# A change to a kernel

A Trainium2 kernel in raw Bass. Each change is traced through the code before it is run; then its result is given, and at the end why.

## The inputs

From the reference program:

~~~python
D_MODEL = 1024
BATCH = 1
SEQ = 256
DEPTH = 1
DEC_BATCH = 1
DEC_SEQ = 2048
PAST_LEN = 256
GRID_W = 64
N_HEADS_A = 8
HEAD_DIM = 64
W_A = N_HEADS_A * HEAD_DIM
W_B = 512
CONV_K = 31
CONV_PAD = CONV_K // 2
WIN_R_MAX = 8
WIN_C = 16
EPS = 1e-6
PROJ_SPLITS = (W_A, 2 * W_A, 3 * W_A, 4 * W_A, 4 * W_A + 2 * W_B, 4 * W_A + 3 * W_B)
D_IN = 4 * W_A + 3 * W_B + 2 * D_MODEL
kernel_name = "gated_natten_conformer_prefix_diffusion"
_drawn_inputs = setup_inputs
def setup_inputs(seed: int = 0) -> dict:
    key = jax.random.key(seed)
    ks = jax.random.split(key, 20)
    n = jax.random.normal
    f32 = jnp.float32
    return {
        "x_prompt": n(ks[0], (BATCH, SEQ, D_MODEL), f32),
        "x_sample": n(ks[1], (DEC_BATCH, DEC_SEQ, D_MODEL), f32),
        "cache_k": n(ks[2], (DEC_BATCH, DEPTH, PAST_LEN, N_HEADS_A, HEAD_DIM), f32),
        "cache_v": n(ks[3], (DEC_BATCH, DEPTH, PAST_LEN, N_HEADS_A, HEAD_DIM), f32),
        "c": n(ks[4], (DEC_BATCH, D_MODEL), f32),
        "c_ctx": n(ks[5], (D_MODEL,), f32),
        "rms_g": 1.0 + 0.1 * n(ks[6], (DEPTH, D_MODEL), f32),
        "w_ada": 0.5 * D_MODEL ** -0.5 * n(ks[7], (DEPTH, D_MODEL, 3 * D_MODEL), f32),
        "b_ada": 0.01 * n(ks[8], (DEPTH, 3 * D_MODEL), f32),
        "w_in": D_MODEL ** -0.5 * n(ks[9], (DEPTH, D_MODEL, D_IN), f32),
        "b_in": 0.01 * n(ks[10], (DEPTH, D_IN), f32),
        "rel_bias": 0.1 * n(ks[11], (DEPTH, N_HEADS_A, 2 * WIN_R_MAX - 1, 2 * WIN_C - 1), f32),
        "dw_w": CONV_K ** -0.5 * n(ks[12], (DEPTH, CONV_K, W_B), f32),
        "dw_b": 0.01 * n(ks[13], (DEPTH, W_B), f32),
        "ln_g": 1.0 + 0.1 * n(ks[14], (DEPTH, W_B), f32),
        "ln_b": 0.01 * n(ks[15], (DEPTH, W_B), f32),
        "w_proj_a": W_A ** -0.5 * n(ks[16], (DEPTH, W_A, D_MODEL), f32),
        "w_proj_b": W_B ** -0.5 * n(ks[17], (DEPTH, W_B, D_MODEL), f32),
        "w_out": D_MODEL ** -0.5 * n(ks[18], (DEPTH, D_MODEL, D_MODEL), f32),
        "final_g": 1.0 + 0.1 * n(ks[19], (D_MODEL,), f32),
    }
def setup_inputs(seed=0):
    import zlib
    import numpy as np
    out = dict(_drawn_inputs(seed))
    spreads = {}
    factors = {'cache_k': 8.0,
     'cache_v': 7.398,
     'b_ada': 4.474,
     'b_in': 6.309,
     'rel_bias': 64.0,
     'dw_b': 8.0,
     'ln_g': 7.644,
     'ln_b': 64.0}
    for name, (base, spread) in spreads.items():
        noise = np.random.default_rng([zlib.crc32(name.encode()), seed]).standard_normal(out[name].shape)
        drawn = base * np.exp(spread * noise) if base else spread * noise
        out[name] = __import__('jax').numpy.asarray(drawn.astype(out[name].dtype))
    for name, factor in factors.items():
        out[name] = (out[name] * factor).astype(out[name].dtype)
    return out
~~~

## The kernel

This version passes the check below. Parts that the changes do not touch are left out, as marked.

~~~python
from contextlib import ExitStack
import numpy as np
import concourse.bass as bass
from concourse import mybir
F32 = mybir.dt.float32
F32R = mybir.dt.float32r
BF16 = mybir.dt.bfloat16
ALU = mybir.AluOpType
ACT = mybir.ActivationFunctionType
AX_X = mybir.AxisListType.X
ds = bass.ds
P = 128
D = 1024
KC = D // P
LAT, CTX = 2048, 256
TOK = LAT + CTX
HEADS, DH = 8, 64
WA = WB = 512
TAPS, PAD = 31, 15
# ... lines 20 to 28 left out
R_BIN, R_DWB, R_LNG, R_LNB, R_RMS, R_BADA, R_C = 0, 44, 48, 52, 56, 64, 88
R_END = R_C + 2 * KC
CHUNKS = [(0, 512), (512, 512), (1024, 512), (1536, 512), (LAT, CTX)]
PREP = [0, 1, 2, 4, 3]
STEPS = [(c, k) for c in PREP for k in range(KC)]
TURNED_BY = list(range(4, 20)) + [21, 23, 24, 26, 28, 30, 31, 32] + list(range(33, 41))
GROUP_A = GROUP_B = None
HT_W = 8
UW = PAD + LAT + PAD + CTX + PAD
# ... lines 38 to 43 stand in the diff
    z = [("z", c + P * i) for c in (ZA0, ZB0) for i in range(4)]
    g = [("g", G0 + P * i) for i in range(16)]
    glu = [(("gate", GB0 + P * i), ("glu", GA0 + P * i)) for i in range(4)]
# ... lines 47 to 51 left out
def unit_list(blocks):
    units = [(blocks[n][0], n, c) for c in PREP[:4] for n in range(3)]
    units += [(blocks[n][0], n, 3) for n in range(3)]
    n = 3
    while n < len(blocks) - 3:
# ... lines 57 to 72 left out
def modulation(nc, io, cst, hT_hi, hT_lo):
# ... lines 74 to 126 left out
    taps_at, at = {}, 0
# ... lines 128 to 150 left out
    io.gate = nc.dram_tensor("gate_rows_dram", (2, D), F32, kind="Internal").ap()
    io.q_hi, io.q_lo = (nc.dram_tensor(f"q_{h}_rows", (WA, TOK), F32, kind="Internal").ap() for h in ("hi", "lo"))
    io.k_hi, io.k_lo = (nc.dram_tensor(f"k_{h}_rows", (WA, KW), F32, kind="Internal").ap() for h in ("hi", "lo"))
    io.mem = mem = nc.sbuf_base - 2 * KC * HT_W * 4 - 4 * D
    used = [0]
    def put(name, shape, dtype=F32, at=None):
        size = int(np.prod(shape[1:])) * 4
        if at is None:
            at = used[0]
            used[0] = (at + size + 31) // 32 * 32
        return nc.alloc_sbuf_tensor_at(name, shape, dtype, offset=mem + at), at
    io.stack = ctx = ExitStack()
    sem = lambda n: ctx.enter_context(nc.semaphore(n))
    h_hi, h_lo, hi_at, lo_at = {}, {}, {}, {}
    for c, (_, w) in enumerate(CHUNKS):
        h_hi[c], hi_at[c] = put(f"h_hi{c}", [P, KC, w], F32R)
        h_lo[c], lo_at[c] = put(f"h_lo{c}", [P, KC, w], F32R)
    w_hi, _ = put("w_hi", [P, 3, KC, P], F32R)
    w_lo, _ = put("w_lo", [P, 3, KC, P], F32R)
    raw, _ = put("w_raw", [P, 2, KC, P])
    ostg, out_at = put("out_stage", [P, 3, 512])
    ohi, _ = put("out_hi", [P, 3, 512], F32R, at=out_at)
    hf, hf_at = put("h_f32", [P, 3, 512])
    olo, _ = put("out_lo", [P, 3, 512], F32R, at=hf_at)
    silu_c, _ = put("silu_c", [P, 2 * KC])
    ssum, _ = put("ssum", [P, 18])
    tmp, _ = put("rms_tmp", [P, 4])
    rstd, _ = put("rstd", [P, 18])
    half, _ = put("minus_half", [P, 4])
    scale1, _ = put("scale1", [P, KC, 2], at=out_at + 1024)
    bias1, _ = put("scale_bias1", [P, KC], at=out_at + 1024 + 64)
    ones, _ = put("ones_col", [P, 1])
    u_buf, u_at = put("glu_out", [P, UW])
    acc, acc_at = put("conv_acc", [P, 2, 776])
    vbias, _ = put("v_bias", [P, WA])
    square = nc.alloc_sbuf_tensor_at("square", [P, D], BF16, offset=mem + u_at + 16384)
    rows, _ = put("param_rows", [P, P], at=out_at)
    c_rows, _ = put("cond_rows", [2 * KC, P], at=out_at + 512)
    taps, _ = put("tap_rows", [P, P], at=out_at + 1536)
# ... lines 190 to 196 stand in the diff
    gacc, _ = put("gate_acc", [P, 2, 256], at=acc_at)
    grow, _ = put("gate_row", [1, 2, 256], at=acc_at + 2048)
    gbias, _ = put("gate_bias", [1, 2, 256], at=acc_at + 4096)
# ... lines 200 to 209 stand in the diff
    half_set, ones_set, sq_done, rms_done, xn_done = sem("half_set"), sem("ones_set"), sem("sq_done"), sem("rms_done"), sem("xn_done")
    tr_done, hf_done, hi_done, lo_done = sem("tr_done"), sem("hf_done"), sem("h_hi_done"), sem("h_lo_done")
    w_in, w_hid, w_lod = [sem("w_in0"), sem("w_in1")], sem("w_hi_done"), sem("w_lo_done")
    mm, ev_act, ev_dve = sem("unit_mm"), sem("evac_act"), sem("evac_dve")
    out_d, conv_d = [sem(f"out_dma{s}") for s in range(3)], [sem("conv_dma0"), sem("conv_dma1")]
    u_pad, tap_done = sem("u_pad"), sem("tap_done")
    gacc_done, gmm_done, grow_done, grow_out = sem("gate_acc_done"), sem("gate_mm"), sem("gate_row_done"), sem("gate_row_out")
    gchain = sem("gate_chain")
    low_d, ck_in, full_done = [sem(f"low_dma{s}") for s in range(3)], sem("ck_in"), sem("k_full")
# ... lines 219 to 231 left out
    def load_w(sp, n):
        if n >= 2:
            sp.wait_ge(w_lod, n - 1)
        col = blocks[n][1]
        sp.dma_start(raw[:, n % 2], io.w_in[:, col:col + P].rearrange("(c p) n -> p c n", p=P)).then_inc(w_in[n % 2], 16)
# ... lines 237 to 244 stand in the diff
                sp.dma_start(wada[i][:, h], io.w_ada[:, col:col + 256].rearrange("(c p) n -> p c n", p=P)
                             ).then_inc(ada_in[i], 16)
        def load_gate(g):
# ... lines 248 to 252 left out
            sp.dma_start(wgate[:], io.w_ada[:, col:col + 256].rearrange("(c p) n -> p c n", p=P)).then_inc(gate_in, 16)
            sp.dma_start(gbias[:, g % 2], io.b_ada[col:col + 256].unsqueeze(0)).then_inc(gb_in[g % 2], 16)
        def store_gate(g):
            sp.wait_ge(grow_done, g + 1)
            sp.dma_start(io.gate[:, 256 * g:256 * g + 256].unsqueeze(0), grow[:]).then_inc(grow_out, 16)
        for r, a in ((0, io.c_ctx), (KC, io.c)):
# ... lines 259 to 270 stand in the diff
        pad3 = table_pad[:].rearrange("h (r c) -> h r c", c=BW_C)
        sp.dma_start(pad3[:, 4:19, 8:39], io.rel_bias).then_inc(tab_in, 16)
        load_w(sp, 3)
        sp.wait_ge(tr_done, 8)
        load_x(2)
        load_x(3)
        sp.wait_ge(tab_in, 16)
        for c in range(QC):
            sp.dma_start(io.table[:, c], table_pad[:, QC - 1 - c:QC - 1 - c + ST]).then_inc(tab_out, 16)
        load_w(sp, 4)
        sp.wait_ge(tr_done, 16)
        load_x(4)
        for u, (kind, n, c) in enumerate(units):
            if u in stores:
                s = slot_of[u]
                wait_evicted(sp, u)
                if kind in split_kinds:
                    row = blocks[n][1] - (Q0 if kind == "q" else K0)
                    at, w = (TOK, CTX) if kind == "ck" else CHUNKS[c]
# ... lines 290 to 312 left out
            if (n, c) == (2, 3):
                sp.wait_ge(tr_done, len(STEPS))
                load_gate(0)
                sp.dma_start(vbias[:], io.b_in[V0:V0 + WA].partition_broadcast(P)).then_inc(vb_in, 16)
# ... lines 317 to 325 left out
            for b, w in conv_stores.get(u, ()):
                j = 3 * b + w
                sp.wait_ge(tap_done, TAPS * (j + 1))
# ... lines 329 to 346 left out
    def za_stored(sp):
        for s in range(3):
            sp.wait_ge(out_d[s], za_out[s])
    def front_pool(pool):
# ... lines 351 to 360 stand in the diff
            pool.tensor_scalar(tmp[:, 0:w], ssum[:, t], 1.0 / D, EPS, ALU.mult, ALU.add).then_inc(rms_done, 1)
            pool.wait_ge(rms_done, 2 * j + 1)
            pool.tensor_tensor(rstd[:, t], tmp[:, 0:w], half[:, 0:w], ALU.pow).then_inc(rms_done, 1)
    def front_act(act, first_exponents):
        for r, a, n in ((R_BIN, io.b_in, 44), (R_DWB, io.dw_b, 4), (R_LNG, io.ln_g, 4), (R_LNB, io.ln_b, 4),
                        (R_RMS, io.rms_g, 8), (R_BADA, io.b_ada, 24)):
            act.dma_start(rows[r:r + n, :], a.rearrange("(r p) -> r p", p=P)).then_inc(rows_in, 16)
# ... lines 368 to 377 stand in the diff
                               accum_out=ssum[:, 4 * c + t:4 * c + t + 1]).then_inc(sq_done, 1)
                sq[0] += 1
        def high(n):
# ... lines 381 to 384 left out
            act.activation(w_hi[:, n % 3], raw[:, n % 2], ACT.Copy, scale=scale).then_inc(w_hid, 1)
        def modulate(s):
            c, k = STEPS[s]
            w, g = CHUNKS[c][1], 0 if c == 4 else 1
            if s < KC and s % 2 == 0:
                act.wait_ge(mod_done, 3 * (s // 2) + 3)
            act.wait_ge(tr_done, s + 1)
            if s >= 3:
                act.wait_ge(lo_done, s - 2)
            act.activation(hf[:, s % 3, 0:w], psX[:, s % 3, 0:w], ACT.Identity,
                           bias=cst.shift[:, k, g:g + 1], scale=cst.scale[:, k, g:g + 1]).then_inc(hf_done, 1)
        def evict(u):
# ... lines 397 to 400 left out
            w = CTX if kind in ("sk", "ck") else CHUNKS[c][1]
            func = {"z": ACT.Silu, "g": ACT.Sigmoid, "gate": ACT.Sigmoid}.get(kind, ACT.Identity)
            act.wait_ge(mm, u + 1)
            if kind == "gate":
# ... lines 405 to 410 left out
                act.activation(hf[:, i % 3, 0:w], ps[:, u % 4, 0:w], func, bias=bias_of(kind, col)).then_inc(ev_act, 1)
# ... lines 412 to 415 left out
            src = ps[:, u % 4, 0:w]
            if kind == "ck":
                act.activation(ohi[:, s, 0:w], src, ACT.Copy).then_inc(ev_act, 1)
            elif kind == "sk":
                act.activation(ostg[:, s, 0:w], src, ACT.Copy).then_inc(ev_act, 1)
            elif kind == "q" and c < 4:
                act.activation(grouped(ohi[:, s]), tile_order(src), func, bias=bias_of(kind, col)).then_inc(ev_act, 1)
            elif kind in ("q", "k"):
                if kind == "k" and c == 4:
                    act.activation(ostg[:, s, CTX:2 * CTX], src, func, bias=bias_of(kind, col)).then_inc(full_done, 1)
# ... lines 426 to 442 stand in the diff
            if i == 8:
                squares(2)
            if i == 15:
                squares(4)
            if i == 18:
                squares(3)
# ... lines 449 to 452 left out
        for u in range(12, len(units)):
            if u == len(units) - 2:
                first_exponents()
            evict(u)
            for n in done_after.get(u, ()):
# ... lines 458 to 471 stand in the diff
        dve.tensor_copy(cst.taps[:], ps_taps).then_inc(cols_out, 1)
# ... lines 473 to 482 stand in the diff
            dve.wait_ge(w_hid, n + 1)
            scale = -DH ** -0.5 if blocks[n][0] == "q" else 1.0
            dve.scalar_tensor_tensor(w_lo[:, n % 3], raw[:, n % 2], scale, w_hi[:, n % 3].bitcast(F32), ALU.mult,
                                     ALU.subtract).then_inc(w_lod, 1)
        def coefficients(i):
            dve.wait_ge(ada_mm, i + 1)
            if i == 0:
                dve.wait_ge(cols_out, 4)
            k = slice(2 * i, 2 * i + 2)
            wide = lambda a: a.unsqueeze(2).to_broadcast([P, 2, 2])
            dve.tensor_tensor(scale1[:, k], ps_ada[i % 2][:, 1], wide(bias1[:, k]), ALU.add
                              ).then_inc(mod_done, 1)
            dve.tensor_tensor(cst.shift[:, k], ps_ada[i % 2][:, 0],
                              wide(cst.cols[:, R_BADA + 2 * i:R_BADA + 2 * i + 2]), ALU.add).then_inc(mod_done, 1)
            dve.wait_ge(mod_done, 3 * i + 1)
            dve.tensor_tensor(cst.scale[:, k], scale1[:, k], wide(cst.cols[:, R_RMS + 2 * i:R_RMS + 2 * i + 2]),
                              ALU.mult).then_inc(mod_done, 1)
        def split(s):
            c, k = STEPS[s]
            w = CHUNKS[c][1]
            dve.wait_ge(hf_done, s + 1)
            if c == 4 and k == 0:
                dve.wait_ge(tab_out, 16 * QC)
            dve.tensor_copy(h_hi[c][:, k], hf[:, s % 3, 0:w]).then_inc(hi_done, 1)
            dve.wait_ge(hi_done, s + 1)
# ... lines 508 to 540 stand in the diff
            if g:
                dve.wait_ge(gmm_done, g)
            for kc in range(KC):
                for e in range(2):
                    by = silu_c[:, e * KC + kc:e * KC + kc + 1]
                    if kc == 0:
                        op = dve.tensor_scalar(gacc[:, e], wgate[:, kc], by, None, ALU.mult)
                    else:
                        dve.wait_ge(gchain, 14 * g + 2 * (kc - 1) + e + 1)
                        op = dve.scalar_tensor_tensor(gacc[:, e], wgate[:, kc], by, gacc[:, e], ALU.mult, ALU.add)
                    op.then_inc(gchain if kc < KC - 1 else gacc_done, 1)
        def gate_bias(g):
            dve.wait_ge(gmm_done, g + 1)
            dve.wait_ge(gb_in[g % 2], 16 * (g // 2) + 16)
            if g:
                dve.wait_ge(grow_out, 16 * g)
            dve.tensor_tensor(grow[:], psG[0:1].rearrange("p (e n) -> p e n", e=2),
                              gbias[:, g % 2].unsqueeze(1).to_broadcast([1, 2, 256]), ALU.add).then_inc(grow_done, 1)
        for u in range(12, len(units)):
            kind, n, c = units[u]
            col = blocks[n][1]
            if kind == "v":
                if n == 7 and c == 0:
                    dve.wait_ge(vb_in, 16)
# ... lines 565 to 569 left out
                dve.tensor_tensor(ostg[:, s, 256 * (c % 2):256 * (c % 2) + 256], ps[:, u % 4, 0:256],
                                  vbias[:, vcol], ALU.add).then_inc(ev_dve, 1)
# ... lines 572 to 589 left out
            if kind == "glu":
# ... lines 591 to 593 left out
                if c == 0 and b:
                    dve.wait_ge(tap_done, 3 * TAPS * b)
# ... lines 596 to 599 left out
                dve.scalar_tensor_tensor(u_buf[:, at:at + w], ps[:, u % 4, 0:w], cst.cols[:, col // P:col // P + 1],
                                         hf[:, sigs[u] % 3, 0:w], ALU.add, ALU.mult).then_inc(ev_dve, 1)
# ... lines 602 to 616 left out
            if u in taps_at:
                b, first, count = taps_at[u]
                for i in range(first, first + count):
                    w, k = divmod(i, TAPS)
                    j = 3 * b + w
                    src, dst = u_buf[:, CW * w + k:CW * w + k + CW], acc[:, j % 2, 0:CW]
                    tap = cst.taps[:, 4 * k + b:4 * k + b + 1]
                    if i == 0:
                        dve.wait_ge(ev_dve, on_dve[glu_last[b]])
                    if k == 0:
# ... lines 627 to 630 left out
                        op = dve.tensor_scalar(dst, src, tap, cst.cols[:, R_DWB + b:R_DWB + b + 1], ALU.mult, ALU.add)
                    else:
                        dve.wait_ge(tap_done, TAPS * j + k)
                        op = dve.scalar_tensor_tensor(dst, src, tap, dst, ALU.mult, ALU.add)
                    op.then_inc(tap_done, 1)
    def front_pe(pe, first_scores):
# ... lines 637 to 659 stand in the diff
            if k == 0:
                pe.wait_ge(xn_done, sum(CHUNKS[e][1] // P for e in PREP[:PREP.index(c) + 1]))
            if s >= 3:
                pe.wait_ge(hf_done, s - 2)
            for t in range(CHUNKS[c][1] // P):
                tr = pe.transpose(psX[:, s % 3, P * t:P * t + P], xs[c][:, t, P * k:P * k + P], cst.ident[:])
            tr.then_inc(tr_done, 1)
# ... lines 667 to 672 left out
        def products(u, k):
            kind, n, c = units[u]
            s = n % 3
            first, last = k == 0, k == KC - 1
            if kind == "v":
                e, at = (4, P * c - LAT) if P * c >= LAT else (c // 4, P * (c % 4))
                tok = slice(at, at + P)
                out = ps[:, u % 4, 0:256].rearrange("p (b n) -> p b n", b=2)
                pair = slice(s, s + 2)
                pe.matmul(out, h_hi[e][:, k, tok], w_hi[:, pair, k], start=first, stop=False)
                pe.matmul(out, h_hi[e][:, k, tok], w_lo[:, pair, k], start=False, stop=False)
                op = pe.matmul(out, h_lo[e][:, k, tok], w_hi[:, pair, k], start=False, stop=last)
            else:
                out = ps[:, u % 4, 0:CHUNKS[c][1]]
                pe.matmul(out, w_hi[:, s, k], h_hi[c][:, k], start=first, stop=False)
                pe.matmul(out, w_hi[:, s, k], h_lo[c][:, k], start=False, stop=False)
                op = pe.matmul(out, w_lo[:, s, k], h_hi[c][:, k], start=False, stop=last)
            if last:
                op.then_inc(mm, 1)
        def turn_keys(u):
# ... lines 693 to 697 left out
                pe.wait_ge(full_done, row // P + 1)
            for t in range(2):
# ... lines 700 to 732 stand in the diff
            gates_due[u + 3] = g
        for u in range(12, len(units)):
# ... lines 735 to 742 left out
            if u in gates_due:
# ... lines 744 to 748 left out
                if g:
                    pe.wait_ge(grow_done, g)
# ... lines 751 to 757 stand in the diff
def project(nc, io, cst, hT_hi, hT_lo, group, g, xn):
    return
QR, QC = 8, 16
BANDS = [(0, 12, 0), (4, 16, 1), (12, 16, 1), (20, 12, 2)]
SETS = [(0, 24, 0), (8, 32, 1), (24, 32, 1), (40, 24, 2)]
# ... lines 763 to 779 left out
def window_masks():
# ... lines 781 to 787 left out
    for (kc0, w, ct), b in zip(SETS, range(4)):
        c = QC * b + q % QC
        lo = np.clip(c - WIN_C // 2, 0, GRID - WIN_C)[:, None]
        kc = kc0 + np.arange(w)[None]
        cm[ct, :, :w] = np.where((kc >= lo) & (kc < lo + WIN_C), 0, MASKED)
    return rm, cm
def attend(nc, io, cst):
    ctx = io.stack
    sem = lambda n: ctx.enter_context(nc.semaphore(n))
    used = [0]
    def put(name, shape, dtype=F32):
        at = used[0]
        used[0] = (at + int(np.prod(shape[1:])) * 4 + 31) // 32 * 32
        return nc.alloc_sbuf_tensor_at(name, shape, dtype, offset=io.mem + at)
# ... lines 802 to 811 left out
    io.scores_at = used[0]
# ... lines 813 to 817 left out
    io.attn_end, io.room = 181280, nc.sbuf_top - io.mem
# ... lines 819 to 823 left out
    qk_in, v_in, win_in = [sem("qk_in0"), sem("qk_in1")], [sem("v_in0"), sem("v_in1")], sem("win_in")
    mask_in, z_in, zero_set = sem("mask_in"), [sem("z_in0"), sem("z_in1")], sem("zero_set")
    col_done, tab_done = sem("cols_done"), sem("tables_done")
    s_mm, red, exp_done = sem("scores_mm"), sem("minima"), sem("exp_done")
    tr_done, pt_dve, pt_act, pv_done, z_scaled = (sem("probs_turned"), sem("pt_dve"), sem("pt_act"), sem("pv_done"),
                                                  sem("z_scaled"))
    inv_done, wide_done, y_done, y_out = sem("inv_done"), sem("inv_spread"), sem("y_done"), [sem("y_out0"), sem("y_out1")]
# ... lines 831 to 834 left out
    def keys_of(buf, n, i):
        if i >= LT:
            return None, buf[n % 2][:, LAT:TOK]
        kr0, nr, _ = BANDS[i // 4]
        kc0, w, _ = SETS[i % 4]
# ... lines 840 to 859 left out
        for half in range(0 if BODY[m][1] < LT else 1, 2):
# ... lines 861 to 867 left out
    def wait_copied(pe, user):
        m, half = user
        pe.wait_ge((pt_dve, pt_act)[half], m + 1)
# ... lines 871 to 873 left out
    def y_rows(n, half, part):
        rows = slice(DH * n, DH * n + DH)
        if part == 2:
            return rows, slice(LAT + P * half, LAT + P * half + P), slice(LAT // 2, LAT // 2 + P)
        at = LAT // 2 * part + 512 * half
        return rows, slice(at, at + 512), slice(512 * part, 512 * part + 512)
    def store_y(sp, n, part):
        sp.wait_ge(y_done, PPH * n + Y_PARTS[part][1])
        for half in range(2):
            rows, tok, at = y_rows(n, half, part)
            sp.dma_start(io.ya[rows, tok], y_sb[DH * half:DH * half + DH, n % 2, at]).then_inc(y_out[n % 2], 16)
# ... lines 885 to 889 left out
    io.wait_bank, io.store_last_y, io.wait_y_stored, io.wait_ln_bank = wait_bank, store_last_y, wait_y_stored, wait_ln_bank
# ... lines 891 to 901 left out
    def _(sp):
        def load_qk(n):
            if n >= 2:
                sp.wait_ge(s_mm, TPH * (n - 1))
            u, rows = n % 2, slice(DH * n, DH * n + DH)
# ... lines 907 to 935 left out
        def load_z(n):
            if n >= 2:
                sp.wait_ge(y_done, PPH * (n - 1))
            for half in range(2):
                for part in range(3):
                    rows, tok, at = y_rows(n, half, part)
# ... lines 942 to 973 left out
    def _(pe):
# ... lines 975 to 989 left out
        def turn_probs(m):
# ... lines 991 to 1009 left out
            rest = half_of(1)
# ... lines 1011 to 1020 left out
        def weigh_values(k):
# ... lines 1022 to 1032 left out
            for j in range(max(len(b) for b in both)):
                for e in range(2):
                    if j < len(both[e]):
                        rows, slot, v = both[e][j]
                        last = j == len(both[e]) - 1
# ... lines 1038 to 1054 left out
    def _(dve):
# ... lines 1056 to 1121 left out
    def _(act):
# ... lines 1123 to 1133 left out
        def copy_rest(m):
# ... lines 1135 to 1139 left out
            first = 0 if nb else 1
            act.activation(pT[:, m % 4, 3 + first:6], ps_t[TURN_BANK[m, 1]][:, first:3], ACT.Copy).then_inc(pt_act, 1)
        def spread(k):
# ... lines 1143 to 1145 left out
            act.activation(inv_wide[:, k % 2], inv[:, k % 2].unsqueeze(2).to_broadcast([P, 2, DH]), ACT.Copy).then_inc(wide_done, 1)
# ... lines 1147 to 1160 left out
    def _(pool):
# ... lines 1162 to 1209 left out
XR = 5
# ... lines 1211 to 1214 left out
def tail(nc, io, cst):
    T = Tail()
    ctx = io.stack
    sem = lambda n: ctx.enter_context(nc.semaphore(n))
    size = lambda shape: (int(np.prod(shape[1:])) * 4 + 31) // 32 * 32
    def at(name, shape, where, dtype=F32):
# ... lines 1221 to 1232 left out
    for c, (_, w) in enumerate(MC):
# ... lines 1234 to 1240 left out
    half = at("ln_half", [P, 1], stats + 192)
# ... lines 1242 to 1252 left out
    for h, where in enumerate((X_AT, X_AT + 16384, X_AT + 16384, 32768, 0, 0)):
        kind, dtype = (("hi", F32R), ("lo", F32R), ("raw", F32))[h % 3]
        (wo_hi, wo_lo, wo_raw)[h % 3][h // 3] = at(f"wo{h // 3}_{kind}", [P, KC, 512], where, dtype)
# ... lines 1256 to 1260 left out
    x_t = [at(f"x_out{i}", [P, D], w) for i, w in enumerate((65536, g_at + 4096, g_at + 8192, g_at, g_at + 12288))]
    square = nc.alloc_sbuf_tensor_at("z_square", [P, 512], BF16, offset=io.mem + ln_at + 16384)
    ssum, tot, var, rs = (at(n, s, ln_at + 16384 + 1024 + 160 * i) for i, (n, s) in enumerate((
        ("z_ssum", [P, NTOK, 2]), ("z_total", [P, NTOK]), ("z_var", [P, NTOK]), ("z_rstd", [P, NTOK]))))
    fg, gate_bc = at("final_g", [P, D], F0 + 16384), at("gate_rows", [P, 2, D], F0 + 16384 + 4096)
# ... lines 1266 to 1272 stand in the diff
    n_done, t_back, lin_done, act_done, yb_done, yb_hid, yb_lod = (sem(n) for n in (
        "ln_n", "ln_back", "ln_lin", "ln_act", "yb_done", "yb_hid", "yb_lod"))
    g_in, mm, g_done, m_done, m_hid, m_lod = ([sem(f"g_in{i}") for i in range(3)], sem("proj_mm"), sem("gated"),
                                              sem("m_done"), sem("m_hid"), sem("m_lod"))
    m_out = [sem(f"m_out{i}") for i in range(MR)]
    mo_hid, mo_lod = sem("mo_hid"), sem("mo_lod")
    wo_hid, wo_lod = sem("wo_hid"), sem("wo_lod")
    x_in, const_in, act_pair = [sem(f"xo_in{i}") for i in range(XR)], sem("const_in"), sem("act_pair")
    mm2, sc_done, z_done, sq_done, r_done, fin_done = (sem(n) for n in ("out_mm", "scaled", "z_done", "z_sq", "z_rs", "y_fin"))
    y_out = [sem(f"yo{i}") for i in range(XR)]
# ... lines 1283 to 1298 left out
        src = io.proj[ZB0:ZB0 + WB, 256 * e:256 * e + 256]
        sp.dma_start(zb_pair[e][:], src.rearrange("(b p) t -> p b t", p=P)).then_inc(zb0_in, 16)
    def load_wp(sp):
        for o in range(8):
            for j, src in enumerate((io.w_proj_a, io.w_proj_b)):
                sp.dma_start(wp_raw[:, o, 4 * j:4 * j + 4], src[:, P * o:P * o + P]
                             .rearrange("(k p) n -> p k n", p=P)).then_inc(weights_in[o], 16)
    def load_ya(sp, c):
        col, w = MC[c]
        sp.dma_start(y_raw[c][:, 0:4], io.ya[:, col:col + w].rearrange("(k p) t -> p k t", p=P)).then_inc(rows_in[c], 16)
# ... lines 1309 to 1311 left out
        src = io.conv[:, P * lt:P * lt + P].rearrange("(b p) t -> p b t", p=P)
# ... lines 1313 to 1315 left out
        src = io.proj[ZB0:ZB0 + WB, P * lt:P * lt + P].rearrange("(b p) t -> p b t", p=P)
# ... lines 1317 to 1330 left out
    def load_mo(sp, c):
# ... lines 1332 to 1334 left out
        sp.dma_start(mo_raw[c][:], io.m[:, col:col + w].rearrange("(k p) t -> p k t", p=P)).then_inc(rows_in[c], 16)
    def load_wo(sp, p):
        sp.dma_start(wo_raw[p // 4][:, :, P * (p % 4):P * (p % 4) + P], io.w_out[:, P * p:P * p + P]
                     .rearrange("(k p) n -> p k n", p=P)).then_inc(weights_in[p], 16)
# ... lines 1339 to 1342 left out
    def load_x(sp, p):
        if p >= XR:
            sp.wait_ge(y_out[p % XR], 16 * (p // XR))
        sp.dma_start(x_t[p % XR][:], rows_of(p, True)).then_inc(x_in[p % XR], 16)
    def tail_sync(sp):
# ... lines 1348 to 1354 left out
        for og in range(40):
            c, o = divmod(og, 8)
            s = 2 * o + 1
            if c:
                for i, (lt, _, _) in enumerate(turns(c)):
                    if i >= 2:
                        _, a, b = turns(c)[i - 2]
# ... lines 1362 to 1445 left out
    def tail_pe(pe):
        for n, (c, o, branch) in enumerate(M_UNITS):
# ... lines 1448 to 1452 left out
            if c == 0:
                pe.wait_ge(wp_lod, o + 1)
# ... lines 1455 to 1459 left out
            for k in range(4):
# ... lines 1461 to 1463 left out
                last = pe.matmul(out, wp_lo[:, o, kk], y_hi[c][:, kk], start=False, stop=(k == 3))
            last.then_inc(mm, 1)
# ... lines 1466 to 1471 left out
        for i, (p, h) in enumerate(OUT_UNITS):
# ... lines 1473 to 1486 left out
            for k in range(KC):
# ... lines 1488 to 1491 left out
                last = pe.matmul(out, mo_lo[c][:, k, tok:tok + P], wo_hi[h][:, k], start=False, stop=(k == KC - 1))
            last.then_inc(mm2, 1)
# ... lines 1494 to 1501 left out
    def back(act, lt):
# ... lines 1503 to 1505 left out
        for b in range(4):
            src = ln_bank(lt, True)[:, P * b:P * b + P]
            dst = cv_pair[lt // 2][:, b, P * (lt % 2):P * (lt % 2) + P] if lt < 4 else act_sb[:, lt % 2, b]
            op = act.activation(dst, src, ACT.Identity if lt < 4 else ACT.Silu, bias=cst.cols[:, R_LNB + b:R_LNB + b + 1],
                                scale=cst.cols[:, R_LNG + b:R_LNG + b + 1])
        op.then_inc(lin_done if lt < 4 else act_done, 1)
    def silu_pair(act, e):
        act.wait_ge(lin_done, 2 * e + 2)
        act.activation(cv_pair[e][:], cv_pair[e][:], ACT.Silu).then_inc(act_pair, 1)
    def yb_parts(lt):
        c = TILE_CHUNK[lt]
        if lt < 4:
            return cv_pair[lt // 2][:], c, slice(0, 256)
        tok = P * (lt - first_tile(c))
        return act_sb[:, lt % 2], c, slice(tok, tok + P)
    def yb_high(act, lt):
        src, c, tok = yb_parts(lt)
        act.wait_ge(yb_done, yb_count(lt))
        act.activation(y_hi[c][:, 4:8, tok], src, ACT.Copy).then_inc(yb_hid, 1)
    def ya_high(act, c, j):
# ... lines 1526 to 1535 stand in the diff
        return i // 2 + 2 if i >= 4 and i % 2 == 0 and i // 2 + 2 < NTOK else None
    def mo_part(p):
        t = OUT_TILES[p]
        c = TILE_CHUNK[t]
        return c, slice(P * (t - first_tile(c)), P * (t - first_tile(c)) + P)
    def mo_high(act, p):
        c, tok = mo_part(p)
        act.wait_ge(rows_in[c], 32)
# ... lines 1544 to 1547 left out
        act.activation(mo_hi[c][:, :, tok], mo_raw[c][:, :, tok], ACT.Copy).then_inc(mo_hid, 1)
    WP_AT = [4, 6, 7, 9, 10, 12, 14, 15]
    WO_AT = [3, 5, 6, 7, 10, 12, 13, 14]
    def tail_act(act):
        for n, (c, o, branch) in enumerate(M_UNITS):
# ... lines 1553 to 1555 left out
            if c == 4 and branch:
                act.wait_ge(m_done, 32 + o + 1)
                act.activation(mo_hi[4][:, o], m_raw[:, o % MR], ACT.Copy).then_inc(m_hid, 1)
# ... lines 1559 to 1589 left out
        src, c, tok = yb_parts(lt)
# ... lines 1591 to 1600 left out
        src, c, tok = yb_parts(lt)
# ... lines 1602 to 1607 left out
    def wp_low(dve, o):
        dve.wait_ge(wp_hid, o + 1)
        dve.tensor_tensor(wp_lo[:, o], wp_raw[:, o], wp_hi[:, o].bitcast(F32), ALU.subtract).then_inc(wp_lod, 1)
# ... lines 1611 to 1756 left out
    io.proj = nc.dram_tensor("proj", (D_IN, TOK), F32, kind="Internal").ap()
    io.v = nc.dram_tensor("v_tokens", (TOK, WA), F32, kind="Internal").ap()
    io.conv = nc.dram_tensor("conv", (WB, TOK), F32, kind="Internal").ap()
    io.ya = nc.dram_tensor("ya", (WA, TOK), F32, kind="Internal").ap()
    io.m = nc.dram_tensor("merged", (D, TOK), F32, kind="Internal").ap()
    io.table = nc.dram_tensor("shifted_bias", (HEADS, QC, ST), F32, kind="Internal").ap()
    cst = Arrays()
    with ExitStack() as ctx:
        sb = lambda n, s, d=F32: ctx.enter_context(nc.sbuf_tensor(n, s, d))
        cst.ident = sb("ident", [P, P])
        cst.cols = sb("param_cols", [P, R_C])
        cst.taps = sb("taps", [P, 4 * TAPS])
        cst.qbias = sb("q_bias", [P, 4])
        cst.shift, cst.scale = sb("shift", [P, KC, 2]), sb("scale", [P, KC, 2])
        cst.gate = sb("gate_rows_2", [2, D])
# ... lines 1772 to 1785 left out
    arrays, io = {}, Arrays()
# ... lines 1787 to 1807 left out
~~~

## The check

Each version is built for the chip and then run in the instruction-level simulator with its race detector on. The run must end, and the outputs must be finite and agree with the reference within bounds. A version can fail by a data race, a semaphore race, a deadlock, NaN or inf, wrong values, a read of memory that it has not written, or a refusal by the build. The simulator fills memory that was never written with NaN and refuses most reads of bytes that still belong to an earlier tile.

## Change 1, to the kernel above

~~~diff
--- before.py
+++ after.py
@@ -38,6 +38,7 @@
 OW = LAT + PAD + CTX
 CW = OW // 3
 CONV_QUOTA = 4
+RMS = [(0, 0, 4), (1, 0, 2), (1, 2, 2), (2, 0, 4), (4, 0, 2), (3, 0, 4)]
 def block_list():
     q, k = [("q", Q0 + P * i) for i in range(4)], [("k", K0 + P * i) for i in range(4)]
     v = [("v", V0 + P * i) for i in range(4)]
@@ -190,7 +191,9 @@
     x_at = {0: hi_at[3], 1: lo_at[3], 2: hi_at[3], 4: lo_at[3], 3: u_at}
     xs = {c: put(f"x_rows{c}", [P, CHUNKS[c][1] // P, D], at=x_at[c])[0] for c in PREP}
     wada = [put(f"w_ada{i}", [P, 2, KC, 256], at=a)[0] for i, a in enumerate((hi_at[2], lo_at[2], hi_at[1], lo_at[1]))]
-    ada_row, _ = put("ada_row", [2, 2, 512], at=out_at + 2048)
+    ada_row, _ = put("ada_row", [P, 2, 512], at=out_at + 2048)
+    silu_wide, _ = put("silu_wide", [P, KC, 32], at=u_at)
+    fold, _ = put("fold_rows", [P, 2], at=u_at + 1024)
     table_pad, _ = put("table_pad", [HEADS, BT], at=hi_at[4])
     wgate, _ = put("w_gate", [P, KC, 256], at=u_at)
     ck, _ = put("cache_keys", [P, 2, WA], at=u_at)
@@ -200,10 +203,11 @@
     io.banks = banks = ctx.enter_context(nc.psum_tensor("banks", [P, 8, 512], F32))
     ps, psG, psX = banks[:, 0:4], banks[:, 4], banks[:, 5:8]
     ps_rows, ps_taps, ps_c = psX[:, 0, 0:R_C], psX[:, 1, 0:4 * TAPS], psX[:, 2, 0:2 * KC]
-    ps_sum = [ps[0:2, 3, 0:512], psG[0:2, 0:512]]
+    ps_sum = [ps[:, 3, 0:512], psG[:, 0:512]]
     ps_ada = [a.rearrange("p (h m g) -> p h m g", m=2, g=2) for a in (ps[:, 3, 0:8], psG[:, 0:8])]
     ident_in, rows_in, c_in, x_in = sem("ident_in"), sem("rows_in"), sem("c_in"), [sem(f"x_in{c}") for c in range(5)]
-    ada_in, gate_in, gb_in, vb_in = [sem(f"ada_in{i}") for i in range(4)], sem("gate_in"), [sem("gate_bias_in0"), sem("gate_bias_in1")], sem("vb_in")
+    x_half_in, wide_set = sem("x_half_in"), sem("wide_set")
+    ada_in, gate_in, gb_in, vb_in = [sem(f"weights_in{i}") for i in range(8)], sem("gate_in"), [sem("gate_bias_in0"), sem("gate_bias_in1")], sem("vb_in")
     tab_zero, tab_in, tab_out = sem("tab_zero"), sem("tab_in"), sem("tab_out")
     turned, cols_out, silu_done, ada_mm, mod_done = sem("turned"), sem("cols_out"), sem("silu_done"), sem("ada_turned"), sem("mod_done")
     ada_sum, ada_out = sem("ada_sum"), sem("ada_out")
@@ -237,8 +241,12 @@
     def front_sync(sp, load_first):
         def load_x(c):
             at, w = CHUNKS[c]
-            src = io.x_prompt if c == 4 else io.x_sample[at:at + w]
-            sp.dma_start(xs[c][:], src.rearrange("(t p) d -> p t d", p=P)).then_inc(x_in[c], 16)
+            src = (io.x_prompt if c == 4 else io.x_sample[at:at + w]).rearrange("(t p) d -> p t d", p=P)
+            if c == 1:
+                sp.dma_start(xs[c][:, 0:2], src[:, 0:2]).then_inc(x_half_in, 16)
+                sp.dma_start(xs[c][:, 2:4], src[:, 2:4]).then_inc(x_in[c], 16)
+            else:
+                sp.dma_start(xs[c][:], src).then_inc(x_in[c], 16)
         def load_ada(i):
             for h in range(2):
                 col = h * D + 256 * i
@@ -259,12 +267,12 @@
             sp.dma_start(c_rows[r:r + KC, :], a.rearrange("(r p) -> r p", p=P)).then_inc(c_in, 16)
         sp.dma_start(cst.ident[:], io.ident).then_inc(ident_in, 16)
         load_ada(0)
+        load_x(0)
         load_ada(1)
-        load_x(0)
+        load_w(sp, 0)
         load_ada(2)
-        load_w(sp, 0)
+        load_w(sp, 1)
         load_ada(3)
-        load_w(sp, 1)
         load_w(sp, 2)
         load_x(1)
         sp.wait_ge(tab_zero, 1)
@@ -351,10 +359,9 @@
         pool.memset(half[:], -0.5).then_inc(half_set, 1)
         pool.wait_ge(half_set, 1)
         tiles = 0
-        for j, c in enumerate(PREP):
-            w = CHUNKS[c][1] // P
+        for j, (c, first, w) in enumerate(RMS):
             tiles += w
-            t = slice(4 * c, 4 * c + w)
+            t = slice(4 * c + first, 4 * c + first + w)
             pool.wait_ge(sq_done, tiles)
             if j:
                 pool.wait_ge(rms_done, 2 * j)
@@ -368,10 +375,17 @@
         act.dma_start(taps[0:4 * TAPS, :], io.dw_w.rearrange("k (b p) -> (k b) p", p=P)).then_inc(rows_in, 16)
         act.wait_ge(turned, 1)
         act.activation(silu_c[:], ps_c, ACT.Silu).then_inc(silu_done, 1)
+        act.wait_ge(wide_set, 1)
+        act.activation(silu_wide[:, :, 0:2], ps_c.rearrange("p (g k) -> p k g", g=2), ACT.Silu).then_inc(silu_done, 1)
         sq = [0]
-        def squares(c):
-            act.wait_ge(x_in[c], 16)
-            for t in range(CHUNKS[c][1] // P):
+        def row_of(i):
+            act.wait_ge(ada_sum, i + 1)
+            if i >= 2:
+                act.wait_ge(ada_mm, i - 1)
+            act.activation(ada_row[:, i % 2], ps_sum[i % 2], ACT.Copy).then_inc(ada_out, 1)
+        def squares(c, half=None):
+            act.wait_ge(x_half_in if half == 0 else x_in[c], 16)
+            for t in range(CHUNKS[c][1] // P) if half is None else range(2 * half, 2 * half + 2):
                 if sq[0]:
                     act.wait_ge(sq_done, sq[0])
                 act.activation(square[:], xs[c][:, t], ACT.Square,
@@ -426,17 +440,26 @@
                 act.activation(ohi[:, s, 0:w], src, func, bias=bias_of(kind, col)).then_inc(ev_act, 1)
             else:
                 act.activation(ostg[:, s, 0:w], src, func, bias=bias_of(kind, col)).then_inc(ev_act, 1)
+        row_of(0)
         squares(0)
         high(0)
-        for s in range(3):
+        row_of(1)
+        for s in range(4):
             modulate(s)
         high(1)
+        row_of(2)
+        modulate(4)
+        modulate(5)
+        row_of(3)
         high(2)
-        modulate(3)
-        modulate(4)
-        squares(1)
-        s = 5
+        modulate(6)
+        squares(1, 0)
+        modulate(7)
+        squares(1, 1)
+        s = KC
         for i, upto in enumerate(TURNED_BY):
+            if i < KC - 1:
+                continue
             while s < upto:
                 modulate(s)
                 s += 1
@@ -458,14 +481,11 @@
                 if n + 3 < nb:
                     high(n + 3)
     def front_dve(dve):
+        dve.memset(silu_wide[:], 0.0).then_inc(wide_set, 1)
         dve.memset(table_pad[:], 0.0).then_inc(tab_zero, 1)
         dve.memset(ones[:], 1.0).then_inc(ones_set, 1)
-        def row_of(i):
-            dve.wait_ge(ada_sum, i + 1)
-            if i >= 2:
-                dve.wait_ge(ada_mm, i - 1)
-            dve.tensor_copy(ada_row[:, i % 2], ps_sum[i % 2]).then_inc(ada_out, 1)
-        row_of(0)
+        dve.wait_ge(ident_in, 16)
+        dve.tensor_reduce(fold[:], cst.ident[:].rearrange("p (g c) -> p c g", g=4)[:, 0:2], AX_X, ALU.add).then_inc(wide_set, 1)
         dve.wait_ge(turned, 2)
         dve.tensor_copy(cst.cols[:, 0:R_C], ps_rows).then_inc(cols_out, 1)
         dve.wait_ge(turned, 3)
@@ -473,10 +493,10 @@
         dve.wait_ge(cols_out, 2)
         dve.tensor_scalar(cst.qbias[:], cst.cols[:, 0:4], -DH ** -0.5, None, ALU.mult).then_inc(cols_out, 1)
         dve.tensor_scalar(bias1[:], cst.cols[:, R_BADA + KC:R_BADA + 2 * KC], 1.0, None, ALU.add).then_inc(cols_out, 1)
-        def normalize(c):
-            j = PREP.index(c)
+        def normalize(j):
+            c, first, n = RMS[j]
             dve.wait_ge(rms_done, 2 * j + 2)
-            for t in range(CHUNKS[c][1] // P):
+            for t in range(first, first + n):
                 dve.tensor_scalar(xs[c][:, t], xs[c][:, t], rstd[:, 4 * c + t:4 * c + t + 1], None, ALU.mult
                                   ).then_inc(xn_done, 1)
         def low(n):
@@ -508,33 +528,34 @@
             dve.tensor_tensor(h_lo[c][:, k], hf[:, s % 3, 0:w], h_hi[c][:, k].bitcast(F32), ALU.subtract
                               ).then_inc(lo_done, 1)
         coefficients(0)
-        row_of(1)
+        normalize(0)
+        low(0)
         coefficients(1)
-        normalize(0)
-        row_of(2)
+        for s in range(4):
+            split(s)
+        low(1)
         coefficients(2)
-        low(0)
-        for s in range(3):
-            split(s)
-        row_of(3)
-        low(1)
+        split(4)
+        split(5)
+        coefficients(3)
         low(2)
-        split(3)
-        split(4)
-        coefficients(3)
-        s = 5
+        split(6)
+        split(7)
+        normalize(1)
+        normalize(2)
+        s = KC
         for i, upto in enumerate(TURNED_BY):
+            if i < KC - 1:
+                continue
             while s < upto:
                 split(s)
                 s += 1
-            if i == 2:
-                normalize(1)
             if i == 10:
-                normalize(2)
+                normalize(3)
             if i == 16:
                 normalize(4)
             if i == 19:
-                normalize(3)
+                normalize(5)
         pending = []
         def gate_products(g):
             dve.wait_ge(gate_in, 16 * g + 16)
@@ -637,23 +658,23 @@
         pe.wait_ge(ident_in, 16)
         pe.wait_ge(c_in, 32)
         pe.transpose(ps_c, c_rows[:], cst.ident[0:2 * KC, 0:2 * KC]).then_inc(turned, 1)
-        pe.wait_ge(silu_done, 1)
-        sc = silu_c[:].rearrange("p (g k) -> p k g", g=2)
-        def ada_products(i, kcs):
-            if kcs[0] == 0:
-                pe.wait_ge(ada_in[i], 32)
-                if i >= 2:
-                    pe.wait_ge(mod_done, 3 * (i - 1))
-            for kc in kcs:
-                last = pe.matmul(ps_sum[i % 2], sc[:, kc], wada[i][:, :, kc], start=(kc == 0), stop=(kc == KC - 1))
-            if kcs[-1] == KC - 1:
-                last.then_inc(ada_sum, 1)
+        pe.wait_ge(silu_done, 2)
+        pe.wait_ge(wide_set, 2)
+        def ada_products(i):
+            pe.wait_ge(ada_in[i], 32)
+            if i >= 2:
+                pe.wait_ge(mod_done, 3 * (i - 1))
+            for r in range(KC // 4):
+                for g in range(4):
+                    last = pe.matmul(ps_sum[i % 2][32 * g:32 * g + 32], silu_wide[:, 4 * r + g], wada[i][:, :, 4 * r + g],
+                                     start=(r == 0), stop=(r == KC // 4 - 1))
+            last.then_inc(ada_sum, 1)
         def turn_row(i):
             pe.wait_ge(ada_out, i + 1)
             for h in range(2):
                 for m in range(2):
                     at = 256 * h + P * m
-                    last = pe.transpose(ps_ada[i % 2][:, h, m], ada_row[:, i % 2, at:at + P], cst.ident[0:2, 0:2])
+                    last = pe.matmul(ps_ada[i % 2][:, h, m], ada_row[:, i % 2, at:at + P], fold[:], start=True, stop=True)
             last.then_inc(ada_mm, 1)
         def turn(s):
             c, k = STEPS[s]
@@ -700,33 +721,56 @@
                 src = ck[:, t, row:row + P] if kind == "ck" else ostg[:, full_of[n], CTX + P * t:CTX + P * t + P]
                 tr = pe.transpose(ps[:, u % 4, P * t:P * t + P], src, cst.ident[:])
             tr.then_inc(mm, 1)
-        first, rest = range(4), range(4, KC)
-        ada_products(0, range(KC))
-        pe.wait_ge(rows_in, 16 * 7)
-        pe.transpose(ps_rows, rows[0:R_C, :], cst.ident[0:R_C, 0:R_C]).then_inc(turned, 1)
-        pe.transpose(ps_taps, taps[0:4 * TAPS, :], cst.ident[0:4 * TAPS, 0:4 * TAPS]).then_inc(turned, 1)
-        for i in (1, 2, 3):
-            ada_products(i, first)
-            turn_row(i - 1)
-            if i == 3:
-                pe.wait_ge(cols_out, 2)
-                for s in range(3):
-                    turn(s)
-            ada_products(i, rest)
-        s = 3
-        for i, upto in enumerate(TURNED_BY):
-            if i == 1:
-                turn_row(3)
-            while s < upto:
-                turn(s)
-                s += 1
+        def step(i, which):
             pe.wait_ge(lo_done, i + 1)
-            for u in range(3 * (i // KC), 3 * (i // KC) + 3):
-                if i == 0:
+            for u in which:
+                if i < KC:
                     pe.wait_ge(w_lod, units[u][1] + 1)
                 elif i % KC == 0:
                     open_unit(u)
                 products(u, i % KC)
+        ada_products(0)
+        pe.wait_ge(rows_in, 16 * 7)
+        pe.transpose(ps_rows, rows[0:R_C, :], cst.ident[0:R_C, 0:R_C]).then_inc(turned, 1)
+        pe.transpose(ps_taps, taps[0:4 * TAPS, :], cst.ident[0:4 * TAPS, 0:4 * TAPS]).then_inc(turned, 1)
+        turn_row(0)
+        pe.wait_ge(cols_out, 2)
+        ada_products(1)
+        for s in range(3):
+            turn(s)
+        turn_row(1)
+        step(0, [0])
+        turn(3)
+        step(1, [0])
+        turn(4)
+        step(2, [0])
+        turn(5)
+        step(3, [0])
+        ada_products(2)
+        for s in range(4):
+            step(s, [1])
+        turn_row(2)
+        ada_products(3)
+        turn(6)
+        step(4, [0, 1])
+        turn(7)
+        step(5, [0, 1])
+        turn_row(3)
+        for s in range(6):
+            step(s, [2])
+        step(6, [0, 1, 2])
+        step(7, [0, 1])
+        s = KC
+        for i, upto in enumerate(TURNED_BY):
+            if i < KC - 1:
+                continue
+            while s < upto:
+                turn(s)
+                s += 1
+            if i == KC - 1:
+                step(i, [2])
+            else:
+                step(i, range(3 * (i // KC), 3 * (i // KC) + 3))
         pe.wait_ge(lo_done, len(STEPS))
         gates_due = {}
         for u, g in gate_at.items():
@@ -751,7 +795,7 @@
                 pe.matmul(psG[0:1], ones[:], gacc[:].rearrange("p e n -> p (e n)"), start=True, stop=True
                           ).then_inc(gmm_done, 1)
     io.front = (front_sync, front_pool, front_act, front_dve, front_pe)
-    io.za_stored = za_stored
+    io.za_stored, io.weights_in = za_stored, ada_in
     io.front_stored, io.qkv_stored, io.unit_mm, io.units_of_part = (
         front_stored, qkv_stored, mm, [spot(nb - 1, c) + 1 for c in range(4)])
     io.ev_act, io.ev_dve, io.all_units, io.all_act, io.all_dve = ev_act, ev_dve, len(units), n_act, n_dve
@@ -1266,7 +1310,7 @@
     half2 = at("z_half", [P, 1], stats + 224)
     assert stats + 256 <= io.room and 65536 + 4096 <= ln_at
     cv0_in, cv_in, zb0_in, zb_in = sem("cv0_in"), [sem("cv_in0"), sem("cv_in1")], sem("zb0_in"), [sem("zb_in0"), sem("zb_in1")]
-    weights_in, wp_hid, wp_lod = [sem(f"weights_in{o}") for o in range(8)], sem("wp_hid"), sem("wp_lod")
+    weights_in, wp_hid, wp_lod = io.weights_in, sem("wp_hid"), sem("wp_lod")
     rows_in, ya_hid, ya_lod = [sem(f"rows_in{c}") for c in range(5)], sem("ya_hid"), sem("ya_lod")
     half_set, t_in, bn_done, mv_done, rs_done, sh_done = (sem(n) for n in (
         "half_set_t", "ln_t_in", "ln_bn", "ln_mv", "ln_rs", "ln_sh"))
@@ -1526,10 +1570,10 @@
         act.wait_ge(rows_in[c], 16)
         act.activation(y_hi[c][:, 2 * j:2 * j + 2], y_raw[c][:, 2 * j:2 * j + 2], ACT.Copy).then_inc(ya_hid, 1)
     def wp_high(act, o):
-        act.wait_ge(weights_in[o], 32)
+        act.wait_ge(weights_in[o], 32 + (32 if o < 4 else 0))
         act.activation(wp_hi[:, o], wp_raw[:, o], ACT.Copy).then_inc(wp_hid, 1)
     def wo_high(act, p):
-        act.wait_ge(weights_in[p], 48)
+        act.wait_ge(weights_in[p], 48 + (32 if p < 4 else 0))
         col = slice(P * (p % 4), P * (p % 4) + P)
         act.activation(wo_hi[p // 4][:, :, col], wo_raw[p // 4][:, :, col], ACT.Copy).then_inc(wo_hid, 1)
     def tile_at(i):
~~~

### Trace

1. Hunks in order.
- `RMS` is added: six (chunk, first tile, count) parts.
- `ada_row` grows to [P, 2, 512] at `out_at + 2048`. `silu_wide` [P, 8, 32] is placed at `u_at` and `fold` [P, 2] at `u_at + 1024`.
- `ps_sum` takes all 128 partitions of ps bank 3 and psG. `x_half_in` and `wide_set` are new. `ada_in` becomes eight semaphores named `weights_in`.
- SP: chunk 1 of x loads in halves, and the early loads are reordered.
- Pool: the loop runs over `RMS`.
- ACT: it writes `silu_wide`, `row_of` moves here, `squares` gains halves, and the opening order changes.
- DVE: it clears `silu_wide` and makes `fold`. `row_of` goes, `normalize` is keyed by part, and the opening order changes.
- PE: the ada products use four column groups, `turn_row` multiplies by `fold`, `step` is new, and the opening is rewritten.
- Tail: `weights_in` is reused with higher thresholds.

2. `RMS` counts. The running tiles are 4, 6, 8, 12, 14, 18, and ACT issues squares as 4 (chunk 0), 2, 2, 4 (chunk 2), 2 (chunk 4), 4 (chunk 3), which is the same order. `normalize(j)` waits `2 * j + 2`, which matches two increments per part. The PE wait for chunk 1 is 4 + 4 = 8 on `xn_done`, supplied by `normalize(0)`, `normalize(1)` and `normalize(2)`. These agree.

3. Space at `out_at`. `ada_row` holds 2·512·4 = 4096 bytes, from 2048 to 6144, and `out_stage` is 3·512·4 = 6144 bytes. `taps` ends at 1536 + 512 = 2048. There is no overlap.

4. The arithmetic of `fold`. `cst.ident` viewed as `p c g` and summed over g gives 1 where p % 32 == c, for c in 0 and 1. DVE waits `ident_in` 16 first. The product of `ada_row` with `fold` therefore adds the rows 32g + c over the four groups, which are the partial sums for kc = 4r + g. Columns 2 to 31 of `silu_wide` are zero from the memset, so the other rows are finite zeros. ACT waits `wide_set` 1 before writing columns 0:2, and PE waits `silu_done` 2 and `wide_set` 2. The writes before reads are ordered.

5. Legality of the four-group matmul. The outputs are partitions 32g to 32g+32 of one bank, so the column tile follows the output's start partition. Each group's `start` at r = 0 clears only its own quadrant, because the Trainium skill's PSUM page gives the zero region as bank × quadrants written. Groups g = 0..3 are open together in different quadrants, which that page calls independent. All use the full 128 rows, so no different row tiles meet.

6. Is there a deadlock in the opening? PE does `turn_row(0)` after `ada_out` 1, which ACT's first `row_of(0)` supplies from `ada_sum` 1. `turn_row(1)` needs `row_of(1)`, which follows `high(0)` on ACT. `step(0, [0])` needs `lo_done` 1 and `w_lod` 1; DVE does `low(0)`, `coefficients(1)` (with `ada_mm` 2 from `turn_row(1)`), then splits 0 to 3. `turn(3)` waits `hf_done` 1, and `modulate(3)` waits `lo_done` 1. `ada_products(2)` waits `mod_done` 3. `step(s, [1])` waits `w_lod` 2, which comes from `high(1)` and `low(1)` after split 3. `turn_row(2)` gives `coefficients(2)`, then modulates 4 and 5 and `row_of(3)` with `ada_sum` 4 from `ada_products(3)`, issued before `turn(6)`. `turn_row(3)` follows `step(5)`, which needs `lo_done` 6; `split(5)` precedes `coefficients(3)` on DVE. `low(2)` then lets `step(s, [2])` go. No cycle appears in the printed lines.

7. The new residents at `u_at`: who else writes those bytes? `x_at` has `3: u_at`, and `x_rows3` is [P, 4, 1024] in F32, so it covers `u_at` to `u_at + 16384` on every partition. `silu_wide` occupies 0 to 1024 and `fold` 1024 to 1032, both inside. The writer is `load_x(3)`, whose whole body is printed: for c = 3 it is only `sp.dma_start(xs[c][:], src).then_inc(x_in[c], 16)`, with no wait. Its guard in `front_sync` is `sp.wait_ge(tr_done, 8)`, followed by `load_x(2)` and `load_x(3)`. The question is whether `tr_done` 8 follows every PE read of both buffers.

8. `turn(s)` adds one to `tr_done` each time, so 8 is reached by `turn(7)`. The PE order near it is `ada_products(3)`, `turn(6)`, `step(4, [0, 1])`, `turn(7)`, `step(5, [0, 1])`, `turn_row(3)`. The last read of `silu_wide` is in `ada_products(3)`, ahead of `turn(7)`. The tensor-engine page says matmuls start and complete in program order, so `silu_wide` is safe.

9. `fold` is different. `turn_row(3)` reads it in four matmuls, `pe.matmul(ps_ada[i % 2][:, h, m], ..., fold[:], ...)`, after `turn(7)` and after `step(5)`. Could another SP wait place the DMA later? Before the load, SP passes `tab_zero` 1, `load_w(sp, 3)` with `w_lod` 2 (from `low(1)`, before `coefficients(2)`), and `tr_done` 8. None depends on `turn_row(3)`; the wait on `tab_in` comes after `load_x(3)`. Earlier loads are only issued, not followed by waits on `ada_mm`. Conversely, `turn_row(3)` waits `ada_out` 4, and `step(5)` waits `lo_done` 6 and `w_lod`; none depends on `x_in[3]`.

10. So the DMA write of `xs[3]` (tile 0, columns 256 and 257) and the PE read of `fold` are unordered. In the replaced code `turn_row(3)` ran at i == 1, before `turn(4)`, so it preceded `tr_done` 8, and it read `cst.ident`, which is not under `u_at`. If the DMA lands first, the third coefficients' sums use raw x values; if not, they are right. Either way the detector sees the pair on every schedule.

11. Remaining places. `weights_in[o]` for o < 4 holds 32 from the ada loads, then 64 after wp and 80 after wo, matching `32 + 32` and `48 + 32`. PE has already waited for the ada increments. `wada` lies under chunks 1 and 2, whose split comes after `turn_row(3)` through `coefficients(3)`. `load_x(2)` writes `hi_at[3]`, where `xs[0]` was last read by `turn(7)`, so it is covered by `tr_done` 8.

12. Weighing: the counts, PSUM use and opening order hold on the printed lines. The one fault is `load_x(3)` overwriting `fold` with no ordering against `turn_row(3)`. It is present on every schedule, with wrong values only a possible consequence. The forecast is a data race in SBUF between the SP-issued DMA and the PE read.

Verdict before the run: it fails with a data race (chance of passing: 5 in 100).

### Result

The version failed with a data race.

~~~text
RaceCondition: Single-core race (core 0)
WRITE(x_rows3_85) without proper synchronization with prior op READ(fold_rows_92) which is PE instruction #119, but this WRITE is only synchronized with PE instructions through #109. The current op is SDMA packets on HWDGE queue of SP (qSPDynamicHW) engines 0,1,2,3,4,5,6,7,8,9,10,11,12,13,14,15 (#20 on engine 0).
Prior Instruction I-1769 :  PE Matmult out=[dt.float32@banks_set+2054:[[4096, 128], [1, 2]]] in=[dt.float32@fold_rows_92_set:[[2, 128], [1, 2]], dt.float32@ada_row_90_set+896:[[1024, 128], [1, 128]]] start_tensor_calc=True stop_tensor_calc=True tile_size=(128, 128) tile_position=(0, 0)  update:S[ada_turned]++1
Current Instruction I-222 :  SP DMACopy out=[dt.float32@x_rows3_85_set:[[4096, 128], [1024, 4], [1, 1024]]] in=[dt.float32@in_x_sample_set+1572864:[[1024, 128], [131072, 4], [1, 1024]]] queue=qSPDynamicHW mode=Copy oob_is_err=True cce_op=AluOpType.bypass single_packet=False ant_dge_precooked=True  update:S[x_in3]+=16
~~~

## Trying a fix

Steps 7 to 10 found this: `load_x(3)` is the WRITE of `x_rows3_85`, ordered after PE only through #109, while `turn_row(3)` holds the READ of `fold_rows_92`, #119. A repair must order the load after `ada_mm` (`ada_turned`) reaches 4; `load_x(2)` needs nothing more.

~~~diff
--- before.py
+++ after.py
@@ -282,4 +282,5 @@
         sp.wait_ge(tr_done, 8)
         load_x(2)
+        sp.wait_ge(ada_mm, 4)
         load_x(3)
         sp.wait_ge(tab_in, 16)
~~~

Each `turn_row` adds one to `ada_mm`, so 4 arrives only when the last matmul that reads `fold` is done, and `load_x(3)` then follows it. `turn_row(3)` needs the fourth ada load, `lo_done` 6 and `w_lod` 2, all fed by DMAs issued earlier on SP, so no cycle arises. The remaining risk is a second fault hidden behind the first, such as the changed `weights_in` thresholds meeting a left-out wait. Chance of passing: 88 in 100.

The patched version passed the check.

The run confirms that the added wait closes the race and leaves no deadlock; the patched version was not run on a chip. It cures the fault and keeps the whole change, but `load_x(3)` no longer overlaps `turn_row(3)`. "must order the load" is too strong: `fold` could lie outside `x_rows3`. "all fed by DMAs issued earlier on SP" is false: the `rows_in` loads are issued on ACT.

## Why change 1 failed

The deciding rule, in the Trainium skill's overview page, is that the engines run independently and synchronize only through semaphores. Before the change, the wait on `tr_done` was enough: the last `turn_row` ran before `turn(4)`, and it read nothing under `u_at`.

On a chip the load could land first and `coefficients(3)` would use wrong sums; whether it does in practice is not run.

The trace in hindsight. Steps 7 to 10 decided it, and the message names exactly the pair that they single out.

One phrase of step 10 is off: "the third coefficients' sums". `turn_row(3)` is the fourth, of indices 0 to 3, and feeds `coefficients(3)`.

Step 8's finding that `silu_wide` is safe fits the message, since its last read, in `ada_products(3)`, precedes `turn(7)`. The patched version adds just the one wait and passes, so the PSUM quadrants, the opening order and the `weights_in` thresholds hold together in the simulator, though no run tested any of them alone.

To carry over. When a change puts a new operand in reused SBUF and moves its last read later, check that the waits guarding the overwriting DMA cover the completion of that last read, or an event ordered after it, and not merely the earlier event that they were written for.
